# Prefetch of the first expert layer's output rows for the conformer, moved from the conformer's start to the end of the expert phase, with an earlier hT evacuation on the Vector engine

A Trainium2 kernel in raw Bass, reviewed for correctness before it was run.

## The reference

~~~python
import jax
import jax.numpy as jnp
from jax import lax
import numpy as np
D_MODEL = 1024
BATCH = 1
SEQ = 1024
DEPTH = 2
N_EVEN = (DEPTH + 1) // 2
N_ODD = DEPTH // 2
HEAD_DIM = 64
ATTN_HEADS = D_MODEL // (2 * HEAD_DIM)
ATTN_KV_HEADS = max(1, ATTN_HEADS // 4)
WINDOW = 128
ATTN_BLOCK = 128
SSM_D_INNER = D_MODEL // 2
SSM_HEAD_DIM = 64
SSM_HEADS = SSM_D_INNER // SSM_HEAD_DIM
SSM_GROUPS = 2
SSM_D_STATE = 128
SSM_CONV = 4
SSM_CHUNK = 128
SSM_CONV_CH = SSM_D_INNER + 2 * SSM_GROUPS * SSM_D_STATE
Q_COLS = ATTN_HEADS * HEAD_DIM
KV_COLS = ATTN_KV_HEADS * HEAD_DIM
MIX_WIDTH = Q_COLS + SSM_D_INNER
IN_COLS = Q_COLS + 2 * KV_COLS + SSM_D_INNER + SSM_CONV_CH + SSM_HEADS
CONV_CH = D_MODEL
CONV_KERNEL = 31
MOE_GROUPS = 4
MOE_EXPERTS_PER_GROUP = 8
MOE_EXPERTS = MOE_GROUPS * MOE_EXPERTS_PER_GROUP
MOE_TOP_K = 2
EXPERT_FF = D_MODEL // 2
MOE_BLOCK = 128
RMS_EPS = 1e-6
LN_EPS = 1e-5
kernel_name = 'hybrid_swa_ssd_conformer_hmoe'
def rms_norm(x, g):
    xf = x.astype(jnp.float32)
    y = xf * lax.rsqrt(jnp.mean(xf * xf, axis=-1, keepdims=True) + RMS_EPS)
    return (y * g.astype(jnp.float32)).astype(x.dtype)
def layer_norm(x, g, b):
    xf = x.astype(jnp.float32)
    mu = jnp.mean(xf, axis=-1, keepdims=True)
    var = jnp.mean(jnp.square(xf - mu), axis=-1, keepdims=True)
    y = (xf - mu) * lax.rsqrt(var + LN_EPS)
    return (y * g.astype(jnp.float32) + b.astype(jnp.float32)).astype(x.dtype)
def causal_depthwise_conv(x, w, b):
    k_width, ch = w.shape
    y = lax.conv_general_dilated(
        x, w[:, None, :].astype(x.dtype), window_strides=(1,), padding=[(k_width - 1, 0)],
        dimension_numbers=('NWC', 'WIO', 'NWC'), feature_group_count=ch)
    return y + b.astype(x.dtype)
def sliding_window_sink_attention(q, k, v, sinks):
    bsz, seq, n_heads, dh = q.shape
    n_kv = k.shape[2]
    rep = n_heads // n_kv
    blk = ATTN_BLOCK
    nb = seq // blk
    qb = q.reshape(bsz, nb, blk, n_kv, rep, dh)
    kb = k.reshape(bsz, nb, blk, n_kv, dh)
    vb = v.reshape(bsz, nb, blk, n_kv, dh)
    pad = ((0, 0), (1, 0), (0, 0), (0, 0), (0, 0))
    kk = jnp.concatenate([jnp.pad(kb, pad)[:, :-1], kb], axis=2)
    vv = jnp.concatenate([jnp.pad(vb, pad)[:, :-1], vb], axis=2)
    s = jnp.einsum('bnqkgd,bnskd->bnkgqs', qb, kk).astype(jnp.float32) * (dh ** -0.5)
    qi = jnp.arange(blk)[:, None]
    kj = jnp.arange(2 * blk)[None, :]
    rel = qi + blk - kj
    band = (rel >= 0) & (rel < WINDOW)
    real_key = (jnp.arange(nb)[:, None, None] > 0) | (kj >= blk)[None]
    mask = band[None] & real_key
    s = jnp.where(mask[None, :, None, None], s, -jnp.inf)
    sink = sinks.astype(jnp.float32).reshape(n_kv, rep)[None, None, :, :, None, None]
    m = jnp.maximum(jnp.max(s, axis=-1, keepdims=True), sink)
    p = jnp.exp(s - m)
    denom = jnp.sum(p, axis=-1, keepdims=True) + jnp.exp(sink - m)
    probs = (p / denom).astype(v.dtype)
    o = jnp.einsum('bnkgqs,bnskd->bnqkgd', probs, vv)
    return o.reshape(bsz, seq, n_heads * dh)
def ssd_chunked_scan(x, dt, a_coef, bm, cm):
    bsz, seq, n_heads, hp = x.shape
    n_groups, n_state = bm.shape[2], bm.shape[3]
    r = n_heads // n_groups
    lc = SSM_CHUNK
    nc = seq // lc
    xc = (x.astype(jnp.float32) * dt[..., None]).reshape(bsz, nc, lc, n_groups, r, hp)
    ac = (dt * a_coef).reshape(bsz, nc, lc, n_groups, r)
    bc = bm.astype(jnp.float32).reshape(bsz, nc, lc, n_groups, n_state)
    cc = cm.astype(jnp.float32).reshape(bsz, nc, lc, n_groups, n_state)
    a_cum = jnp.cumsum(ac, axis=2)
    seg = a_cum[:, :, :, None] - a_cum[:, :, None, :]
    tril = jnp.tril(jnp.ones((lc, lc), dtype=bool))[None, None, :, :, None, None]
    decay = jnp.exp(jnp.where(tril, seg, -jnp.inf))
    cb = jnp.einsum('bclgn,bcsgn->bclsg', cc, bc)
    y_diag = jnp.einsum('bclsgr,bcsgrp->bclgrp', cb[..., None] * decay, xc)
    decay_to_end = jnp.exp(a_cum[:, :, -1:] - a_cum)
    states = jnp.einsum('bclgn,bclgrp->bcgrpn', bc, decay_to_end[..., None] * xc)
    chunk_decay = jnp.exp(a_cum[:, :, -1])
    def step(h, inp):
        st, dec = inp
        return h * dec[..., None, None] + st, h
    h0 = jnp.zeros((bsz, n_groups, r, hp, n_state), jnp.float32)
    _, h_in = lax.scan(step, h0, (jnp.swapaxes(states, 0, 1), jnp.swapaxes(chunk_decay, 0, 1)))
    h_in = jnp.swapaxes(h_in, 0, 1)
    y_off = jnp.einsum('bclgn,bcgrpn->bclgrp', cc, h_in) * jnp.exp(a_cum)[..., None]
    return (y_diag + y_off).reshape(bsz, seq, n_heads, hp)
def mamba2_heads(z, xbc, dt, conv_w, conv_b, dt_bias, a_log, d_skip, out_norm_g):
    bsz, seq, _ = z.shape
    xbc = jax.nn.silu(causal_depthwise_conv(xbc, conv_w, conv_b))
    xs, bm, cm = jnp.split(xbc, [SSM_D_INNER, SSM_D_INNER + SSM_GROUPS * SSM_D_STATE], axis=-1)
    dt = jax.nn.softplus(dt.astype(jnp.float32) + dt_bias.astype(jnp.float32))
    a_coef = -jnp.exp(a_log.astype(jnp.float32))
    xh = xs.reshape(bsz, seq, SSM_HEADS, SSM_HEAD_DIM)
    y = ssd_chunked_scan(xh, dt, a_coef,
                         bm.reshape(bsz, seq, SSM_GROUPS, SSM_D_STATE),
                         cm.reshape(bsz, seq, SSM_GROUPS, SSM_D_STATE))
    y = y + d_skip.astype(jnp.float32)[:, None] * xh.astype(jnp.float32)
    y = y.reshape(bsz, seq, SSM_D_INNER) * jax.nn.silu(z.astype(jnp.float32))
    return rms_norm(y, out_norm_g).astype(z.dtype)
def attn_ssd_mixer(h, w_in, q_norm_g, k_norm_g, sinks, conv_w, conv_b, dt_bias, a_log, d_skip,
                   out_norm_g, w_out):
    bsz, seq, _ = h.shape
    proj = h @ w_in
    cuts = np.cumsum([Q_COLS, KV_COLS, KV_COLS, SSM_D_INNER, SSM_CONV_CH]).tolist()
    q, k, v, z, xbc, dt = jnp.split(proj, cuts, axis=-1)
    q = rms_norm(q.reshape(bsz, seq, ATTN_HEADS, HEAD_DIM), q_norm_g)
    k = rms_norm(k.reshape(bsz, seq, ATTN_KV_HEADS, HEAD_DIM), k_norm_g)
    v = v.reshape(bsz, seq, ATTN_KV_HEADS, HEAD_DIM)
    y_attn = sliding_window_sink_attention(q, k, v, sinks)
    y_ssm = mamba2_heads(z, xbc, dt, conv_w, conv_b, dt_bias, a_log, d_skip, out_norm_g)
    return jnp.concatenate([y_attn, y_ssm], axis=-1) @ w_out
def conformer_conv_module(h, w_pw1, b_pw1, w_dw, b_dw, ln_g, ln_b, w_pw2, b_pw2):
    u = h @ w_pw1 + b_pw1
    u = u[..., :CONV_CH] * jax.nn.sigmoid(u[..., CONV_CH:])
    u = causal_depthwise_conv(u, w_dw, b_dw)
    u = jax.nn.silu(layer_norm(u, ln_g, ln_b))
    return u @ w_pw2 + b_pw2
def hierarchical_moe(h, w_group, b_group, w_expert, b_expert, w_gate_up, w_down):
    bsz, seq, dm = h.shape
    n_tok = bsz * seq
    xt = h.reshape(n_tok, dm)
    g_logits = (xt @ w_group).astype(jnp.float32) + b_group.astype(jnp.float32)
    g_sel = jnp.argmax(g_logits, axis=-1)
    g_w = jnp.take_along_axis(jax.nn.softmax(g_logits, axis=-1), g_sel[:, None], axis=-1)[:, 0]
    e_all = (xt @ w_expert).astype(jnp.float32).reshape(n_tok, MOE_GROUPS, MOE_EXPERTS_PER_GROUP)
    e_all = e_all + b_expert.astype(jnp.float32)[None]
    e_logits = jnp.take_along_axis(e_all, g_sel[:, None, None], axis=1)[:, 0]
    top_v, top_i = lax.top_k(e_logits, MOE_TOP_K)
    gate = (g_w[:, None] * jax.nn.softmax(top_v, axis=-1)).reshape(-1)
    eid = (g_sel[:, None] * MOE_EXPERTS_PER_GROUP + top_i).reshape(-1)
    n_slots = n_tok * MOE_TOP_K
    tok = jnp.arange(n_slots) // MOE_TOP_K
    order = jnp.argsort(eid)
    eid_s, tok_s, gate_s = eid[order], tok[order], gate[order]
    counts = jnp.bincount(eid, length=MOE_EXPERTS)
    starts = jnp.cumsum(counts) - counts
    padded = (counts + MOE_BLOCK - 1) // MOE_BLOCK * MOE_BLOCK
    pends = jnp.cumsum(padded)
    pstarts = pends - padded
    row = pstarts[eid_s] + (jnp.arange(n_slots) - starts[eid_s])
    n_rows = n_slots + MOE_EXPERTS * MOE_BLOCK
    n_blocks = n_rows // MOE_BLOCK
    buf = jnp.zeros((n_rows, dm), h.dtype).at[row].set(xt[tok_s])
    block_expert = jnp.minimum(
        jnp.searchsorted(pends, jnp.arange(n_blocks) * MOE_BLOCK, side='right'), MOE_EXPERTS - 1)
    def expert_block(args):
        xb, e = args
        gu = xb @ w_gate_up[e]
        return (jax.nn.silu(gu[:, :EXPERT_FF]) * gu[:, EXPERT_FF:]) @ w_down[e]
    out = lax.map(expert_block, (buf.reshape(n_blocks, MOE_BLOCK, dm), block_expert))
    y_s = out.reshape(n_rows, dm)[row] * gate_s[:, None].astype(h.dtype)
    y = jnp.zeros((n_tok, dm), h.dtype).at[tok_s].add(y_s)
    return y.reshape(bsz, seq, dm)
def setup_inputs(seed: int = 0) -> dict:
    key = jax.random.key(seed)
    ks = iter(jax.random.split(key, 48))
    def nrm(shape, scale):
        return jax.random.normal(next(ks), shape, jnp.float32) * scale
    def gain(shape):
        return 1.0 + nrm(shape, 0.05)
    ne, no = N_EVEN, N_ODD
    u = jax.random.uniform(next(ks), (ne, SSM_HEADS), jnp.float32)
    dt0 = jnp.exp(u * (np.log(0.1) - np.log(0.001)) + np.log(0.001)).astype(jnp.float32)
    dt_bias = dt0 + jnp.log(-jnp.expm1(-dt0))
    a_log = jnp.log(jax.random.uniform(next(ks), (ne, SSM_HEADS), jnp.float32, 1.0, 16.0))
    return {
        'x': nrm((BATCH, SEQ, D_MODEL), 1.0),
        'mix_norm_g': gain((ne, D_MODEL)),
        'w_in': nrm((ne, D_MODEL, IN_COLS), D_MODEL ** -0.5),
        'q_norm_g': gain((ne, HEAD_DIM)),
        'k_norm_g': gain((ne, HEAD_DIM)),
        'attn_sinks': nrm((ne, ATTN_HEADS), 1.0),
        'ssm_conv_w': nrm((ne, SSM_CONV, SSM_CONV_CH), SSM_CONV ** -0.5),
        'ssm_conv_b': nrm((ne, SSM_CONV_CH), 0.02),
        'ssm_dt_bias': dt_bias,
        'ssm_a_log': a_log,
        'ssm_d': gain((ne, SSM_HEADS)),
        'ssm_out_norm_g': gain((ne, SSM_D_INNER)),
        'w_out': nrm((ne, MIX_WIDTH, D_MODEL), MIX_WIDTH ** -0.5),
        'conv_norm_g': gain((no, D_MODEL)),
        'conv_w_pw1': nrm((no, D_MODEL, 2 * CONV_CH), D_MODEL ** -0.5),
        'conv_b_pw1': nrm((no, 2 * CONV_CH), 0.02),
        'conv_w_dw': nrm((no, CONV_KERNEL, CONV_CH), CONV_KERNEL ** -0.5),
        'conv_b_dw': nrm((no, CONV_CH), 0.02),
        'conv_ln_g': gain((no, CONV_CH)),
        'conv_ln_b': nrm((no, CONV_CH), 0.02),
        'conv_w_pw2': nrm((no, CONV_CH, D_MODEL), CONV_CH ** -0.5),
        'conv_b_pw2': nrm((no, D_MODEL), 0.02),
        'moe_norm_g': gain((DEPTH, D_MODEL)),
        'moe_w_group': nrm((DEPTH, D_MODEL, MOE_GROUPS), D_MODEL ** -0.5),
        'moe_b_group': nrm((DEPTH, MOE_GROUPS), 0.01),
        'moe_w_expert': nrm((DEPTH, D_MODEL, MOE_EXPERTS), D_MODEL ** -0.5),
        'moe_b_expert': nrm((DEPTH, MOE_GROUPS, MOE_EXPERTS_PER_GROUP), 0.01),
        'moe_w_gate_up': nrm((DEPTH, MOE_EXPERTS, D_MODEL, 2 * EXPERT_FF), D_MODEL ** -0.5),
        'moe_w_down': nrm((DEPTH, MOE_EXPERTS, EXPERT_FF, D_MODEL), EXPERT_FF ** -0.5),
    }
def reference(x, mix_norm_g, w_in, q_norm_g, k_norm_g, attn_sinks, ssm_conv_w, ssm_conv_b,
              ssm_dt_bias, ssm_a_log, ssm_d, ssm_out_norm_g, w_out,
              conv_norm_g, conv_w_pw1, conv_b_pw1, conv_w_dw, conv_b_dw, conv_ln_g, conv_ln_b,
              conv_w_pw2, conv_b_pw2,
              moe_norm_g, moe_w_group, moe_b_group, moe_w_expert, moe_b_expert,
              moe_w_gate_up, moe_w_down):
    for layer in range(DEPTH):
        i = layer // 2
        if layer % 2 == 0:
            x = x + attn_ssd_mixer(rms_norm(x, mix_norm_g[i]), w_in[i], q_norm_g[i], k_norm_g[i],
                                   attn_sinks[i], ssm_conv_w[i], ssm_conv_b[i], ssm_dt_bias[i],
                                   ssm_a_log[i], ssm_d[i], ssm_out_norm_g[i], w_out[i])
        else:
            x = x + conformer_conv_module(rms_norm(x, conv_norm_g[i]), conv_w_pw1[i], conv_b_pw1[i],
                                          conv_w_dw[i], conv_b_dw[i], conv_ln_g[i], conv_ln_b[i],
                                          conv_w_pw2[i], conv_b_pw2[i])
        x = x + hierarchical_moe(rms_norm(x, moe_norm_g[layer]), moe_w_group[layer],
                                 moe_b_group[layer], moe_w_expert[layer], moe_b_expert[layer],
                                 moe_w_gate_up[layer], moe_w_down[layer])
    return x
_drawn_inputs = setup_inputs
def setup_inputs(seed=0):
    import zlib
    import numpy as np
    out = dict(_drawn_inputs(seed))
    spreads = {}
    factors = {'q_norm_g': 3.902,
     'k_norm_g': 2.784,
     'attn_sinks': 28.789,
     'conv_b_pw1': 2.983,
     'conv_ln_b': 4.027,
     'moe_b_group': 4.512,
     'moe_b_expert': 2.991,
     'conv_b_pw2': 2.735}
    for name, (base, spread) in spreads.items():
        noise = np.random.default_rng([zlib.crc32(name.encode()), seed]).standard_normal(out[name].shape)
        drawn = base * np.exp(spread * noise) if base else spread * noise
        out[name] = jnp.asarray(drawn.astype(out[name].dtype))
    for name, factor in factors.items():
        out[name] = (out[name] * factor).astype(out[name].dtype)
    return out
~~~

## The kernel before

This version passed the check below.

Parts that the change does not touch are left out, as marked.

~~~python
from contextlib import ExitStack
import math
import numpy as np
import concourse.bass as bass
import concourse.mybir as mybir
from concourse.alu_op_type import AluOpType as ALU
F32 = mybir.dt.float32
I32 = mybir.dt.int32
BF16 = mybir.dt.bfloat16
ACT = mybir.ActivationFunctionType
AX = mybir.AxisListType
P = 128
D = 1024
T = 1024
NT = T // P
KD = D // P
DH = 64
NH = 8
NKV = 2
NS = 8
DI = 512
CONV_CH = 1024
SCONV = 4
KC = CONV_CH // P
Q0, K0, DT0, Z0, X0 = 0, 512, 768, 776, 1288
IN_COLS = 2312
TAPS = 31
HALO = TAPS - 1
CT = D // P
NG, EG = 4, 8
NE = NG * EG
FF = 512
KF = FF // P
NR = NG + NE
NEG = -1.0e30
RMS_EPS = 1e-6
LN_EPS = 1e-5
MAX_OVER = NE
TB = 32
FIXED, FULL, LARGE = 2, 2, 14
XB, YB = 3, 6
TURNS, LAST_FULL = 12, 18
SQUARED_EARLY = 6
LOGITS_EARLY = (0, 3)
# ... lines 45 to 52 left out
CAP = capacities()
# ... lines 54 to 58 left out
            assert self.n == self.per, (self.n, self.per)
        self.base, self.n = turn * self.per, 0
    def __call__(self, ins):
        self.n += 1
        ins.then_inc(self.sem, 1)
        self.eng.wait_ge(self.sem, self.base + self.n)
def at(i, n=1):
    return bass.ds(i, n)
def wait(eng, sem, value):
    if not (isinstance(value, int) and value <= 0):
        eng.wait_ge(sem, value)
def semaphores(nc, ctx, suffix=""):
    made = []
    def clear():
        numbers = sorted(s.num for s in made)
        with nc.Block() as block:
            @block.gpsimd
            def _(pool):
                first = 0
                for n in range(1, len(numbers) + 1):
                    if n == len(numbers) or numbers[n] != numbers[n - 1] + 1:
                        pool.sem_clear(range(numbers[first], numbers[n - 1] + 1))
                        first = n
    ctx.callback(clear)
    def make(name):
        made.append(ctx.enter_context(nc.semaphore(name + suffix)))
        return made[-1]
    return make
class Trunk:
    def __init__(self, nc, ins, out):
        self.nc, self.i, self.out = nc, ins, out
    def build(self):
        nc = self.nc
        with ExitStack() as ctx:
            self.ctx = ctx
            sb = lambda name, shape, dt=F32: ctx.enter_context(nc.sbuf_tensor(name, shape, dt))
            self.x = sb("x_res", [P, NT, D])
            self.ident = sb("ident", [P, P])
            self.upper = sb("upper", [P, P])
            self.ones = sb("ones", [P, P])
            self.mhalf = sb("mhalf", [P, 16])
            self.ps = ctx.enter_context(nc.psum_tensor("ps", [P, 8, 512], F32))
            self.rows_loaded = ctx.enter_context(nc.semaphore("rows_loaded"))
            self.router_loaded = ctx.enter_context(nc.semaphore("router_loaded"))
            self.w_loaded = [ctx.enter_context(nc.semaphore(f"w_loaded{p}_")) for p in range(2)]
            self.token_slot = nc.dram_tensor("token_slot", (MAX_OVER * P, 1), I32).ap()
            self.hbuf = nc.dram_tensor("h_rows", (T, D), F32).ap()
            self.ybuf = nc.dram_tensor("y_rows", (2 * T, D), F32).ap()
            self.dma_sems = [{n: ctx.enter_context(nc.semaphore(f"{n}_{layer}")) for n in (
                "table_made", "gathered0", "gathered1", "gathered2", "stored0", "stored1", "stored2", "stored3", "stored4", "stored5",
                "over_gathered", "over_stored", "gu_loaded0", "wd_loaded0")} for layer in range(2)]
            self.w_router = [sb("w_router", [P, KD, NR])] * 2
            self.b_router = [sb("b_router", [P, NR])] * 2
            self.g_moe = [sb("g_moe", [P, KD])] * 2
            self.g_exp = [sb("g_exp", [P, KD])] * 2
            self.m_ss, self.m_rstd = sb("m_ss", [P, NT]), sb("m_rstd", [P, NT])
            self.early_gu = sb("early_gu", [P, CT * (HALO + T)])
            self.early_wd = sb("early_wd", [P, KF * D])
            self.c_rows = sb("c_rows", [P, D // 2])
            self.logits = self.c_rows[:, 0:NT * NR].rearrange("p (i n) -> p i n", i=NT)
            mixer(self)
            self.gates = sb("gates", [P, 2, NT])
            moe(self, 0)
            conformer(self)
            moe(self, 1)
def first_gate_up(k):
    return k.early_gu[:, 0:KD * 2 * FF].rearrange("p (k n) -> p k n", k=KD)
def first_down(k):
    return k.early_wd[:, :].rearrange("p (k n) -> p k n", k=KF)
def load_first_gate_up(k, sp, layer):
    sp.dma_start(first_gate_up(k), k.i["moe_w_gate_up"][layer, 0].rearrange("(p k) n -> p k n", p=P)).then_inc(k.dma_sems[layer]["gu_loaded0"], 16)
def load_first_down(k, sp, layer):
    sp.dma_start(first_down(k), k.i["moe_w_down"][layer, 0].rearrange("(p k) n -> p k n", p=P)).then_inc(k.dma_sems[layer]["wd_loaded0"], 16)
def conformer_w(k):
    return [k.early_wd[:, 2 * KD * P * n:2 * KD * P * (n + 1)].rearrange("p (a k n) -> p a k n", a=2, k=KD) for n in range(2)]
def load_conformer_w(k, sp, c, p):
    wa, wg = conformer_w(k)
    w = k.i["conv_w_pw1"].rearrange("a (k p) n -> p (a k) n", p=P)
    sp.dma_start(wg[:, p, :, :], w[:, :, D + c * P:D + c * P + P]).then_inc(k.w_loaded[p], 16)
    sp.dma_start(wa[:, p, :, :], w[:, :, c * P:c * P + P]).then_inc(k.w_loaded[p], 16)
def load_router(k, sp, n):
    I = k.i
    with k.nc.allow_non_contiguous_dma(reason="router weights and a gain by channel"):
        sp.dma_start(k.w_router[n][:, :, 0:NG], I["moe_w_group"][n].rearrange("(k p) n -> p k n", p=P)).then_inc(k.router_loaded, 16)
        sp.dma_start(k.w_router[n][:, :, NG:NR], I["moe_w_expert"][n].rearrange("(k p) n -> p k n", p=P)).then_inc(k.router_loaded, 16)
        sp.dma_start(k.g_moe[n][:], I["moe_norm_g"][n].rearrange("(k p) -> p k", p=P)).then_inc(k.router_loaded, 16)
        sp.dma_start(k.g_exp[n][:], I["moe_norm_g"][n].rearrange("(p k) -> p k", k=KD)).then_inc(k.router_loaded, 16)
        sp.dma_start(k.b_router[n][:, 0:NG], I["moe_b_group"][n].partition_broadcast(P)).then_inc(k.router_loaded, 16)
        sp.dma_start(k.b_router[n][:, NG:NR], I["moe_b_expert"][n].rearrange("g e -> (g e)").partition_broadcast(P)).then_inc(k.router_loaded, 16)
def mixer(k):
    nc, x, ident, upper, ones, mhalf, ps = k.nc, k.x, k.ident, k.upper, k.ones, k.mhalf, k.ps
    I = k.i
    G_IN, CONV_B, CONV_W, G_SSM, G_QK, ROWS = 0, 1, 2, 6, 7, 8
    with ExitStack() as ctx:
        sb = lambda name, shape, dt=F32: ctx.enter_context(nc.sbuf_tensor(name, shape, dt))
        sem = semaphores(nc, ctx)
        w_in = sb("w_in_sb", [P, KD, Z0])
        w_z = k.early_wd[:, :].rearrange("p (k n) -> p k n", k=KD)
# ... lines 157 to 240 left out
        def turns(eng, turn):
# ... lines 242 to 247 left out
            turn(NT - 1, 1, False, False, NT // 2 - 1)
        block = ctx.enter_context(nc.Block())
        @block.sync
        def _(sp):
# ... lines 252 to 272 left out
        def _(pool):
# ... lines 274 to 354 left out
            TURN_LINKS_POOL = 3
# ... lines 356 to 484 left out
        def _(dve):
            def normalise(c, p):
                dve.tensor_scalar(hn[:, :].unsqueeze(1), x[:, at(c), :], rstd[:, at(c)], None, ALU.mult).then_inc(hn_ready, 1)
            def hT_evacuate(c, p):
                dve.wait_ge(hn_turned, c + 1)
                for half in range(2):
# ... lines 491 to 526 left out
            dve.wait_ge(par_ready, 2)
            hT_evacuate(0, 0)
            qk_norm(0)
            convolve(0, 0, 0)
            dve.wait_ge(x1_projected, 1)
            dve.wait_ge(rstd_ready, 2)
            normalise(1, 1)
            hT_evacuate(1, 1)
            convolve(0, 0, 1)
            halo(0, 0)
            dve.wait_ge(rstd_ready, 3)
            dve.wait_ge(small_loaded, 16 * 4)
            BEFORE, TURN = 0, 15
# ... lines 540 to 569 left out
            def turn(c, p, nxt, nxt2, it):
                link.base, link.n = c * TURN + BEFORE, 0
                if nxt and not (isinstance(c, int) and c == 0):
                    hT_evacuate(c + 1, 1 - p)
                dve.wait_ge(qk_turned, c + 1)
                dve.tensor_scalar(qT[:], ps[:, S4, :].rearrange("p (j q) -> p j q", j=4), par[:, 0, G_QK:G_QK + 1], DH ** -0.5, ALU.mult, ALU.mult).then_inc(qT_ready, 1)
# ... lines 576 to 811 left out
def moe(k, layer):
    nc, x, ident, upper, ones, mhalf, ps, I = k.nc, k.x, k.ident, k.upper, k.ones, k.mhalf, k.ps, k.i
    PAD = 1 << 16
    EARLY = LOGITS_EARLY[layer]
    w_router, b_router, g_moe, gates = k.w_router[layer], k.b_router[layer], k.g_moe[layer], k.gates
    g_exp = k.g_exp[layer]
    blocks_of = [(q, tl) for q in range(NE) for tl in range(CAP[q] // TB)]
    first_of = [next(n for n, b in enumerate(blocks_of) if b[0] == q) for q in range(NE)]
    last_of = [first_of[q] + CAP[q] // TB - 1 for q in range(NE)]
    NB = len(blocks_of)
    NSORT = NE - FIXED
    OVER = (NE - 1) % 3
    with ExitStack() as ctx:
        sb = lambda name, shape, dt=F32: ctx.enter_context(nc.sbuf_tensor(f"{name}{layer}", shape, dt))
        sem = semaphores(nc, ctx, str(layer))
        wgu12, wd12 = sb("wgu", [P, 2, KD, 2 * FF]), sb("wd", [P, 2, KF, D])
        wgu = [first_gate_up(k), wgu12[:, 0, :, :], wgu12[:, 1, :, :]]
        wd = [first_down(k), wd12[:, 0, :, :], wd12[:, 1, :, :]]
        third = [wgu[2].rearrange("p k n -> p (k n)"), wd[2].rearrange("p k n -> p (k n)")]
# ... lines 831 to 849 left out
        L = k.logits
# ... lines 851 to 864 left out
        E, W = early([P, NT, NE], 1), early([P, NT, NE], 1)
        M = early([P, 2, NT, NE], 1)
# ... lines 867 to 882 left out
        V = early([P, 2 * NT, NE])
        R = early([P, 2 * NT, P])
# ... lines 885 to 913 left out
        fold_ready, chosen, v_ready = sem("fold_ready"), sem("chosen"), sem("m_v_ready")
        over_ready, padded, table_made = sem("over_ready"), sem("padded"), k.dma_sems[layer]["table_made"]
        dve_link, pool_link = sem("m_dve_link"), sem("m_pool_link")
        gu_loaded = [k.dma_sems[layer]["gu_loaded0"]] + [sem(f"gu_loaded{p}_") for p in range(1, 3)]
        wd_loaded = [k.dma_sems[layer]["wd_loaded0"]] + [sem(f"wd_loaded{p}_") for p in range(1, 3)]
        zeroed = sem("zeroed")
        gathered = [k.dma_sems[layer][f"gathered{n}"] for n in range(XB)]
        stored = [k.dma_sems[layer][f"stored{n}"] for n in range(YB)]
        turned, xT_ready, gu_done, silu_ready, hh_ready = sem("e_turned"), sem("xT_ready"), sem("gu_done"), sem("silu_ready"), sem("hh_ready")
        hhT_ready, d_done, y_ready = sem("hhT_ready"), sem("d_done"), sem("e_y_ready")
        o_gathered, o_stored = k.dma_sems[layer]["over_gathered"], k.dma_sems[layer]["over_stored"]
        o_idx, o_index, o_turned, o_xT, o_gu, o_silu, o_hh, o_d, o_y, o_w = (sem(n) for n in (
            "o_idx", "o_index", "o_turned", "o_xT", "o_gu", "o_silu", "o_hh", "o_d", "o_y", "o_w"))
        waited, sp_waited = sem("e_waited"), sem("sp_waited")
        if layer == 1:
            y_loaded = [sem(f"y_loaded{i}_") for i in range(NT)]
            x_sum, out_done = sem("x_sum"), sem("out_done")
        w_gu = I["moe_w_gate_up"][layer].rearrange("e (p k) n -> e p k n", p=P)
        w_down = I["moe_w_down"][layer].rearrange("e (p k) n -> e p k n", p=P)
        y_quarters = k.ybuf.rearrange("t (g n) -> (t g) n", g=4)
        LOGITS, TABLE, RANKS, TOTALS, SPREAD = 4, 5, 6, 7, 0
        TRN, GU, Y = 0, 2, 6
        GATE, UP, DOWN = 2, 3, 4
# ... lines 937 to 940 left out
        def turns_over(eng, turn):
            n = eng.value_load(n_over[0:1, 0:1], min_val=0, max_val=MAX_OVER)
            with eng.If(n > 0):
                with eng.Fori(0, n) as j:
                    turn(j)
        block = ctx.enter_context(nc.Block())
        @block.sync
        def _(sp):
            sp.wait_ge(consts, 1)
            sp.dma_start(k.token_slot.rearrange("(p n) a -> p (n a)", p=P), pad[:]).then_inc(padded, 16)
            load_down(sp, 1, 1)
            for n in range(2):
                sp.wait_ge(h_stored[n], 16 * NT // 4)
            load_gate_up(sp, 1, 1)
            sp.wait_ge(order_ready, 1)
            for q in range(FIXED, NE):
                e = sp.value_load(order[0:1, q:q + 1], min_val=0, max_val=NE - 1)
                if q == 2:
                    sp.wait_ge(y_index, 1)
                else:
                    sp.wait_ge(gu_done, last_of[q - 3] + 1)
                load_gate_up(sp, e, q % 3)
                if q == 2:
                    sp.wait_ge(over_ready, 1)
                else:
                    sp.wait_ge(d_done, last_of[q - 3] + 1)
                load_down(sp, e, q % 3)
            if layer == 0:
                load_conformer_rows(k, sp)
                sp.wait_ge(d_done, last_of[NE - 2] + 1)
                for c in range(2):
                    load_conformer_w(k, sp, c, c)
            sp.wait_ge(gu_done, NB)
            sp.wait_ge(d_done, NB)
            for n in range(YB):
                sp.wait_ge(stored[n], 16 * len(range(n, NB, YB)))
            sp.wait_ge(table_made, 16 * 2 * NT)
            sp.wait_ge(over_ready, 1)
            def over(j):
                sp.dma_start(over_slot[:], k.token_slot[bass.ds(j * P, P), :]).then_inc(o_idx, 16)
                e = sp.value_load(over_expert[0:1, at(j)], min_val=0, max_val=NE - 1)
                sp.dma_start(wgu[OVER], w_gu[at(e)].rearrange("a p k n -> p (a k) n")).then_inc(o_w, 16)
                sp.dma_start(wd[OVER], w_down[at(e)].rearrange("a p k n -> p (a k) n")).then_inc(o_w, 16)
                sp.wait_ge(o_stored, j * 16 + 16)
                sp.sem_inc(sp_waited, 1)
            turns_over(sp, over)
            if layer == 1:
                for i in range(NT):
                    for j in range(2):
                        sp.dma_start(wgu[j][:, i, :], k.ybuf.rearrange("(j p n) d -> j p n d", j=2, n=NT)[j, :, i, :]).then_inc(y_loaded[i], 16)
                for i in range(NT):
                    sp.wait_ge(x_sum, 2 * i + 2)
                    sp.dma_start(k.out[0, i * P:(i + 1) * P, :], x[:, i, :]).then_inc(out_done, 16)
                sp.wait_ge(out_done, 16 * NT)
        @block.scalar
        def _(act):
            junk = y[:, 0:4, :].rearrange("p a n -> p (a n)")
            for i in range(SQUARED_EARLY, NT):
                if i > SQUARED_EARLY:
                    act.wait_ge(squared, i - SQUARED_EARLY)
                act.activation(junk, x[:, i, :], ACT.Square, accum_out=ss[:, i:i + 1]).then_inc(squared, 1)
            for i in range(NT):
                if i == SQUARED_EARLY:
                    act.wait_ge(rstd_ready, 1)
                if i >= 4 and i % 2 == 0:
                    act.wait_ge(h_stored[i // 2 % 2], 16 * (i // 4))
                act.activation(h[:, i % 4, :].rearrange("q (k p) -> q k p", k=KD), x[:, i, :].rearrange("q (p k) -> q k p", k=KD),
                               ACT.Copy, scale=rstd[:, i:i + 1]).then_inc(h_ready, 1)
                if i % 2:
                    act.wait_ge(h_ready, i + 1)
                    act.dma_start(h_rows[:, i - 1:i + 1, :], h[:, i % 4 - 1:i % 4 + 1, :]).then_inc(h_stored[i // 2 % 2], 16)
            act.wait_ge(ge_in, 1)
            act.activation(ge[:], ge[:], ACT.Exp).then_inc(ge_out, 1)
            act.wait_ge(ex_in, 1)
            act.activation(ex[:], ex[:], ACT.Exp).then_inc(ex_out, 1)
            def y_evacuate(n):
                act.wait_ge(d_done, n + 1)
                if n >= YB:
                    act.wait_ge(stored[n % YB], 16 * (n // YB))
                act.activation(y[:, n % YB, :], ps[:, Y + n % 2, 0:D // 4], ACT.Copy).then_inc(y_ready, 1)
            for n in range(NB):
                act.wait_ge(gu_done, n + 1)
                if n >= 2:
                    act.wait_ge(hh_ready, n - 1)
                act.activation(sg[:, n % 2, :], ps[:, GU + n % 2, 0:P], ACT.Silu).then_inc(silu_ready, 1)
                if n >= 1:
                    y_evacuate(n - 1)
            y_evacuate(NB - 1)
            def over(j):
                act.wait_ge(o_gu, j + 1)
                act.activation(over_sg, ps[:, GATE, :], ACT.Silu).then_inc(o_silu, 1)
# ... lines 1032 to 1037 left out
        def _(pool):
# ... lines 1039 to 1041 left out
            if not EARLY:
                pool.wait_ge(k.router_loaded, 16 * 6 * (layer + 1))
                pool.tensor_tensor(w_router[:, :, :], w_router[:, :, :], g_moe[:, :].unsqueeze(2).to_broadcast([P, KD, NR]), ALU.mult).then_inc(scaled, 1)
            late = slice(SQUARED_EARLY, NT)
# ... lines 1046 to 1116 left out
            def over(j):
# ... lines 1118 to 1123 left out
                pool.sem_inc(waited, 1)
                pool.indirect_dma_start(out=k.ybuf, out_offset=bass.IndirectOffsetOnAxis(ap=over_slot[:, 0:1], axis=0),
                                        in_=over_y, in_offset=None, bounds_check=last_row,
                                        oob_is_err=False).then_inc(o_stored, 16)
# ... lines 1128 to 1234 left out
        def _(dve):
# ... lines 1236 to 1254 left out
            G = L[:, :, 0:NG]
# ... lines 1256 to 1410 left out
            turns_over(dve, over)
            for i in range(NT if layer == 1 else 0):
                dve.wait_ge(y_loaded[i], 32)
                for j in range(2):
                    stt(out=x[:, i, :], in0=wgu[j][:, i, :], scalar=gates[:, j, i:i + 1], in1=x[:, i, :],
# ... lines 1416 to 1418 left out
C_GAIN, C_BA, C_BG, C_BDW, C_LNG, C_LNB, C_ROWS = TAPS, TAPS + 1, TAPS + 2, TAPS + 3, TAPS + 4, TAPS + 5, TAPS + 6
def load_conformer_rows(k, sp):
    I = k.i
# ... lines 1422 to 1426 left out
def conformer(k):
    nc, x, ident, mhalf, ps, I = k.nc, k.x, k.ident, k.mhalf, k.ps, k.i
    HALF = T // 2
    HT = NT // 2
    HS = 15
    STREAM = T // 2
    PAIRS = 16
    SPLIT = (0, 1, CT - 1)
    UNIT_AT = ([(0, 0), (1, 0)] + [(c, h) for c in range(2, CT - 1) for h in range(2)]
               + [(CT - 1, 0), (CT - 1, 1), (0, 1), (1, 1)])
    UNITS = len(UNIT_AT)
    PIECES = ([(0, 0, STREAM // 2), (1, 0, STREAM // 2)] + [(c, 0, STREAM) for c in range(2, CT - 1)]
              + [(CT - 1, 0, STREAM // 2), (CT - 1, STREAM // 2, STREAM), (0, STREAM // 2, STREAM), (1, STREAM // 2, STREAM)])
    FIRST_HALF_PIECES = CT
    NP = len(PIECES)
    ADDED_OF = {n: 4 if PIECES[n][2] - PIECES[n][1] == STREAM else 3 for n in range(NP) if n not in (FIRST_HALF_PIECES - 1, NP - 1)}
    ADDED = max(ADDED_OF.values())
    added_taps = lambda n: ADDED_OF.get(n, 0)
    added_pieces = sorted(ADDED_OF)
    added_before = lambda n: sum(added_taps(m) for m in range(n))
    units_for = lambda n: 1 + max(i for i, (c, h) in enumerate(UNIT_AT) if c == PIECES[n][0] and STREAM // 2 * h < PIECES[n][2])
    steps = lambda n: 2 + PAIRS + 1 + (PAIRS - 1 - added_taps(n) - 1) + (PAIRS - added_taps(n) - 1)
    steps_to = lambda n: sum(steps(m) for m in range(n))
    visit_of = [sum(UNIT_AT[i][0] != UNIT_AT[i - 1][0] for i in range(1, n + 1)) for n in range(UNITS)]
    VISITS = visit_of[-1] + 1
    channels_of = [UNIT_AT[visit_of.index(v)][0] for v in range(VISITS)]
    units_to = [max(n for n in range(UNITS) if visit_of[n] == v) + 1 for v in range(VISITS)]
    with ExitStack() as ctx:
        sb = lambda name, shape, dt=F32: ctx.enter_context(nc.sbuf_tensor(name, shape, dt))
        sem = semaphores(nc, ctx)
        w_pw2 = sb("w_pw2", [P, KD, D])
        conv = sb("conv", [P, CT, T])
        hT = sb("c_hT", [P, KD, T])
        u = k.early_gu[:, 0:2 * CT * (HS + STREAM)].rearrange("p (s c t) -> p s c t", s=2, c=CT)
        wa, wg = conformer_w(k)
        par = sb("par", [P, CT, C_ROWS])
        gs = sb("gs", [P, CT, PAIRS])
        ss, rstd = sb("c_ss", [P, NT]), sb("c_rstd", [P, NT])
        sig = sb("sig", [P, 2, HALF])
        prod = sb("prod", [P, ADDED, T])
        acc = sb("acc", [P, 2, STREAM])
        dd = sb("dd", [P, 2, HS + STREAM])
        stats, mv = sb("stats", [P, NT, 2, 6]), sb("mv", [P, NT, 2])
        rs, nb = sb("rs", [P, NT]), sb("nb", [P, NT])
        scale = prod[:, 0, 0:2 * P].rearrange("p (a t) -> p a t", a=2)
        y0, y1 = conv, w_pw2
        y_rows = k.ybuf.rearrange("(j p n) d -> j p n d", j=2, n=NT)
        tile_squared, tile_rstd = sem("c_tile_squared"), sem("c_tile_rstd")
        un_of = lambda i: hT[:, 4 * (i % 2):4 * (i % 2) + 4, 256:512]
        yT_of = lambda i: hT[:, :, P * (i % 2):P * (i % 2) + P]
        by_stream = lambda ap: ap.rearrange("p (s t) -> p s t", s=2)
        in_turn = lambda ap: ap.rearrange("p (t s) -> p s t", s=2)
        hT_tile = lambda j, i: by_stream(hT[:, j, HALF * (i // HT):HALF * (i // HT) + HALF])[:, :, P // 2 * (i % HT):P // 2 * (i % HT) + P // 2]
        rows_turned, par_ready, x_sum, squared, rstd_ready, scale_ready = (sem(n) for n in (
            "rows_turned", "par_ready", "c_x_sum", "c_squared", "c_rstd_ready", "c_scale_ready"))
        y_loaded = [sem(f"c_y_loaded{i}_") for i in range(NT)]
        turned, hT_low, hT_high, pool_link = sem("c_turned"), sem("hT_low"), sem("hT_high"), sem("c_pool_link")
        w_loaded = k.w_loaded
        pw2_loaded, zeroed, gs_ready = sem("pw2_loaded"), sem("c_zeroed"), sem("gs_ready")
        gate_done, lin_done, sig_ready, gated = sem("gate_done"), sem("lin_done"), sem("sig_ready"), sem("gated")
        tapped, conv_ready = sem("tapped"), sem("conv_ready")
        prod_ready, added = sem("prod_ready"), sem("added")
        turned1, stats_ready, mv_ready, nb_ready = sem("turned1"), sem("stats_ready"), sem("mv_ready"), sem("nb_ready")
        un_ready, biased, turned2, yT_ready, pw2_done, x_added = (sem(n) for n in (
            "un_ready", "biased", "turned2", "c_yT_ready", "pw2_done", "c_x_added"))
        r_scaled, r_turned, r_copied, r_done, r_kept = sem("r_scaled"), sem("r_turned"), sem("r_copied"), sem("r_done"), sem("r_kept")
        EARLY = LOGITS_EARLY[1]
        w_router, g_moe = k.w_router[1], k.g_moe[1]
        rT = [sig[:, :, :].rearrange("p a (k t) -> p (a k) t", t=P), prod[:, 0, :].rearrange("p (k t) -> p k t", t=P),
              acc[:, :, :].rearrange("p a (k t) -> p (a k) t", t=P)]
        block = ctx.enter_context(nc.Block())
        GATE, LIN, TURN1, TURN2 = 0, 1, 4, 6
        BACK, R_TURN, R_LOGITS = 0, 2, 3
        PARAM = 3
        @block.sync
        def _(sp):
            for i in range(NT):
                sp.dma_start(y0[:, i, :], y_rows[0, :, i, :]).then_inc(y_loaded[i], 16)
                sp.dma_start(y1[:, i, :], y_rows[1, :, i, :]).then_inc(y_loaded[i], 16)
            sp.wait_ge(x_sum, 2 * NT)
            sp.dma_start(w_pw2[:, :, :], I["conv_w_pw2"].rearrange("a (k p) n -> p (a k) n", p=P)).then_inc(pw2_loaded, 16)
            for v in range(2, VISITS):
                sp.wait_ge(lin_done, units_to[v - 2])
                load_conformer_w(k, sp, channels_of[v], v % 2)
                if v == CT // 2:
                    load_router(k, sp, 1)
            sp.wait_ge(lin_done, UNITS)
            load_first_down(k, sp, 1)
            sp.wait_ge(prod_ready, 2 * added_before(NP))
            sp.wait_ge(conv_ready, 2 * NP)
            load_first_gate_up(k, sp, 1)
        @block.tensor
        def _(pe):
            def turn_x(i):
                pe.wait_ge(scale_ready, i + 1)
                if i >= 2:
                    pe.wait_ge(hT_low, i - 1)
                    pe.wait_ge(hT_high, 4 * (i - 1))
                for j in range(KD):
                    mm = pe.matmul(ps[:, TURN1 + 2 * (i % 2) + j // 4, (j % 4) * P:(j % 4 + 1) * P], x[:, i, j * P:(j + 1) * P], scale[:, i % 2, :],
                                   start=True, stop=True)
                mm.then_inc(turned, 1)
            def project_gate(n):
                h, p = UNIT_AT[n][1], visit_of[n] % 2
                pe.wait_ge(w_loaded[p], 32 * (visit_of[n] // 2 + 1))
                if n:
                    pe.wait_ge(sig_ready, n)
                for j in range(KD):
                    mm = pe.matmul(ps[:, GATE, :], wg[:, p, j, :], hT[:, j, HALF * h:HALF * h + HALF], start=(j == 0), stop=(j == KD - 1))
                mm.then_inc(gate_done, 1)
            def project_lin(n):
                h, p = UNIT_AT[n][1], visit_of[n] % 2
                if n >= 2:
                    pe.wait_ge(gated, n - 1)
                for j in range(KD):
                    mm = pe.matmul(ps[:, LIN + n % 2, :], wa[:, p, j, :], hT[:, j, HALF * h:HALF * h + HALF], start=(j == 0), stop=(j == KD - 1))
                mm.then_inc(lin_done, 1)
            def turn_conv(i):
                pieces = FIRST_HALF_PIECES if i < HT else NP
                pe.wait_ge(conv_ready, 2 * pieces)
                pe.wait_ge(added, 16 * added_before(pieces))
                if i:
                    pe.wait_ge(un_ready, 2 * i)
# ... lines 1550 to 1626 left out
        def _(act):
# ... lines 1628 to 1638 left out
            def spread(i):
# ... lines 1640 to 1642 left out
                act.activation(by_stream(scale[:, i % 2, :]), in_turn(ident[:]), ACT.Copy, scale=rstd[:, i:i + 1]).then_inc(scale_ready, 1)
            def hT_evacuate(i):
                act.wait_ge(turned, i + 1)
                for j in range(4, KD):
# ... lines 1647 to 1680 left out
            PRODUCTS_BEHIND = {1: (0,), 3: (1,), 5: (2,), 7: (3,), 9: (4,), 11: (5,), 13: (6,)}
            for i in range(NT):
# ... lines 1683 to 1685 left out
                if i >= 2:
                    hT_evacuate(i - 2)
            spread(NT - 1)
            act.wait_ge(squared, NT)
            sigmoid(0)
            hT_evacuate(NT - 2)
            hT_evacuate(NT - 1)
            for n in range(1, UNITS):
                sigmoid(n)
# ... lines 1695 to 1712 left out
        def _(pool):
# ... lines 1714 to 1729 left out
            ROWS_AT = {(FIRST_HALF_PIECES, 0): 0, (FIRST_HALF_PIECES, 2): 1, (FIRST_HALF_PIECES + 1, 0): 2}
# ... lines 1731 to 1749 left out
        def _(dve):
            def combine(i):
                dve.wait_ge(y_loaded[i], 32)
                for j, rows_of in enumerate((y0, y1)):
                    if j:
                        dve.wait_ge(x_sum, 2 * i + 1)
                    dve.scalar_tensor_tensor(out=x[:, i, :], in0=rows_of[:, i, :], scalar=k.gates[:, j, i:i + 1], in1=x[:, i, :],
                                             op0=ALU.mult, op1=ALU.add).then_inc(x_sum, 1)
            def hT_evacuate(i):
                dve.wait_ge(turned, i + 1)
                dve.tensor_tensor(hT[:, 0:4, HALF * (i // HT):HALF * (i // HT) + HALF].rearrange("p j (s t) -> p j s t", s=2)[:, :, :, P // 2 * (i % HT):P // 2 * (i % HT) + P // 2],
# ... lines 1761 to 1784 left out
            GATE_AT = {(1, 30): 2, (2, 12): 4, (2, 34): 5, (3, 12): 6, (3, 34): 7, (4, 12): 8, (4, 34): 9, (5, 12): 10, (5, 34): 11,
                       (6, 12): 12, (6, 34): 13, (7, 20): 14, (8, 8): 15}
            STATS_AT = {(8, 4): 0, (8, 38): 1, (9, 40): 2, (10, 36): 3}
            KEEP_AT = {(10, 14): (0, 0), (10, 33): (0, 1)}
            ADD_AT = {(9, 16): (0, 0), (9, 34): (0, 1), (10, 8): (1, 0), (10, 28): (1, 1)}
# ... lines 1790 to 1798 left out
            def convolve(n):
                c, k0, k1 = PIECES[n]
                base, width = steps_to(n), k1 - k0
                even, odd = u[:, 0, c, :], u[:, 1, c, :]
                sums, out = [acc[:, p, 0:width] for p in range(2)], [in_turn(conv[:, c, 2 * k0:2 * k1])[:, s, :] for s in range(2)]
                dve.wait_ge(gated, units_for(n))
                if n:
                    dve.wait_ge(conv_ready, 2 * n)
                    dve.wait_ge(prod_ready, 2 * added_before(n))
                low, high = max(HS, k0), HS + k1
                dve.tensor_tensor(dd[:, 0, low:high], odd[:, low - 1:high - 1], even[:, low:high], ALU.subtract).then_inc(tapped, 1)
                dve.tensor_tensor(dd[:, 1, low:high], odd[:, low:high], even[:, low:high], ALU.subtract).then_inc(tapped, 1)
                for q in range(PAIRS):
                    src, w = even[:, q + k0:q + k1], gs[:, c, q:q + 1]
                    if q == 0:
                        ins = dve.tensor_scalar(sums[0], src, w, par[:, c, C_BDW:C_BDW + 1], ALU.mult, ALU.add)
                    elif q == 1:
                        ins = dve.tensor_scalar(sums[1], src, w, None, ALU.mult)
                    else:
                        dve.wait_ge(tapped, base + 2 + q - 1)
                        ins = dve.scalar_tensor_tensor(out=sums[q % 2], in0=src, scalar=w, in1=sums[q % 2], op0=ALU.mult, op1=ALU.add)
                    ins.then_inc(tapped, 1)
                    between(n, 2 + q)
                dve.wait_ge(tapped, base + 2 + PAIRS)
                dve.tensor_tensor(sums[0], sums[0], sums[1], ALU.add).then_inc(tapped, 1)
                taps = [PAIRS - 1 - added_taps(n), PAIRS - added_taps(n)]
                step = 2 + PAIRS + 1
                for r in range(taps[1]):
                    for s in range(2):
                        if r < taps[s]:
                            q = r + 1 - s
                            dve.wait_ge(tapped, base + 2 + PAIRS + 1 + (2 * r + s - 1 - (r == taps[0]) if r else 0))
                            ins = dve.scalar_tensor_tensor(out=out[s], in0=dd[:, s, q + k0:q + k1], scalar=par[:, c, 2 * q - 1 + s:2 * q + s],
                                                           in1=out[s] if r else sums[0], op0=ALU.mult, op1=ALU.add)
                            ins.then_inc(conv_ready if r == taps[s] - 1 else tapped, 1)
                            step += 1
                            between(n, step - 1)
            for i in range(NT):
                combine(i)
                if i == 1:
                    dve.wait_ge(par_ready, 2)
                    pairs = par[:, :, 1:TAPS].rearrange("p c (q a) -> p c q a", a=2)
                    dve.tensor_copy(gs[:, :, 0:1], par[:, :, 0:1]).then_inc(gs_ready, 1)
                    dve.tensor_tensor(gs[:, :, 1:PAIRS], pairs[:, :, :, 0], pairs[:, :, :, 1], ALU.add).then_inc(gs_ready, 1)
                if i >= 3:
                    hT_evacuate(i - 3)
            hT_evacuate(NT - 3)
            dve.wait_ge(zeroed, 2)
            dve.wait_ge(gs_ready, 2)
            gate(0)
            hT_evacuate(NT - 2)
            hT_evacuate(NT - 1)
            convolve(0)
            gate(1)
            convolve(1)
            gate(3)
            for n in range(2, NP):
                convolve(n)
            for i in range(2, NT):
                if i > 2 and i + 1 < NT and i + 1 != HT:
                    statistics(i + 1)
                add_to_x(i, 0)
                if i <= EARLY:
                    keep_rows(i - 1, 0)
                add_to_x(i, 1)
                if i <= EARLY:
                    keep_rows(i - 1, 1)
                if i + 1 == HT:
                    statistics(HT)
                if i == EARLY + 2:
                    dve.wait_ge(r_done, EARLY)
                    dve.tensor_copy(k.logits[:, 0:EARLY, :].rearrange("p i n -> p (i n)"), ps[:, R_LOGITS, 0:EARLY * NR]).then_inc(r_kept, 1)
INPUTS = ["x", "mix_norm_g", "w_in", "q_norm_g", "k_norm_g", "attn_sinks", "ssm_conv_w", "ssm_conv_b",
          "ssm_dt_bias", "ssm_a_log", "ssm_d", "ssm_out_norm_g", "w_out", "conv_norm_g", "conv_w_pw1",
          "conv_b_pw1", "conv_w_dw", "conv_b_dw", "conv_ln_g", "conv_ln_b", "conv_w_pw2", "conv_b_pw2",
          "moe_norm_g", "moe_w_group", "moe_b_group", "moe_w_expert", "moe_b_expert", "moe_w_gate_up",
          "moe_w_down"]
def kernel(**inputs):
    import concourse.bacc as bacc
    from concourse.bass_utils import run_bass_kernel_spmd
    nc = bacc.Bacc("TRN2", target_bir_lowering=False, num_devices=1, dynamic_dma_scratch_size=8192)
    arrays, aps = {}, {}
    for name in INPUTS:
        a = np.ascontiguousarray(inputs[name])
        arrays[f"in_{name}"] = a
        aps[name] = nc.dram_tensor(f"in_{name}", a.shape, mybir.dt.from_np(a.dtype), kind="ExternalInput").ap()
    out = nc.dram_tensor("out", (1, T, D), F32, kind="ExternalOutput").ap()
    Trunk(nc, aps, out).build()
    r = run_bass_kernel_spmd(nc, [arrays], core_ids=[0])
    return r.results[0]["out"]
~~~

## The change

The conformer begins by adding the two expert output rows of each token to the residual, and its loads from `ybuf` used to start only after the expert phase had closed. The change issues those sixteen loads from the sync engine at the end of `moe(k, 0)`, so that they fly across the phase boundary. They go into the halves of `wgu12`, whose space `w_pw2` and `conv` take over in the conformer. Their semaphores move to `Trunk` as `c_y_loaded`. With rows arriving sooner, the Vector engine evacuates transposed tile `i - 2` instead of `i - 3` in each trip.

~~~diff
--- before.py
+++ after.py
@@ -99,8 +99,9 @@
             self.mhalf = sb("mhalf", [P, 16])
             self.ps = ctx.enter_context(nc.psum_tensor("ps", [P, 8, 512], F32))
             self.rows_loaded = ctx.enter_context(nc.semaphore("rows_loaded"))
             self.router_loaded = ctx.enter_context(nc.semaphore("router_loaded"))
+            self.c_y_loaded = [ctx.enter_context(nc.semaphore(f"c_y_loaded{i}_")) for i in range(NT)]
             self.w_loaded = [ctx.enter_context(nc.semaphore(f"w_loaded{p}_")) for p in range(2)]
             self.token_slot = nc.dram_tensor("token_slot", (MAX_OVER * P, 1), I32).ap()
             self.hbuf = nc.dram_tensor("h_rows", (T, D), F32).ap()
             self.ybuf = nc.dram_tensor("y_rows", (2 * T, D), F32).ap()
@@ -983,8 +984,12 @@
                 sp.dma_start(wd[OVER], w_down[at(e)].rearrange("a p k n -> p (a k) n")).then_inc(o_w, 16)
                 sp.wait_ge(o_stored, j * 16 + 16)
                 sp.sem_inc(sp_waited, 1)
             turns_over(sp, over)
+            if layer == 0:
+                for i in range(NT):
+                    for j in range(2):
+                        sp.dma_start(wgu12[:, 1 - j, i, :], k.ybuf.rearrange("(j p n) d -> j p n d", j=2, n=NT)[j, :, i, :]).then_inc(k.c_y_loaded[i], 16)
             if layer == 1:
                 for i in range(NT):
                     for j in range(2):
                         sp.dma_start(wgu[j][:, i, :], k.ybuf.rearrange("(j p n) d -> j p n d", j=2, n=NT)[j, :, i, :]).then_inc(y_loaded[i], 16)
@@ -1469,18 +1474,17 @@
         stats, mv = sb("stats", [P, NT, 2, 6]), sb("mv", [P, NT, 2])
         rs, nb = sb("rs", [P, NT]), sb("nb", [P, NT])
         scale = prod[:, 0, 0:2 * P].rearrange("p (a t) -> p a t", a=2)
         y0, y1 = conv, w_pw2
-        y_rows = k.ybuf.rearrange("(j p n) d -> j p n d", j=2, n=NT)
         tile_squared, tile_rstd = sem("c_tile_squared"), sem("c_tile_rstd")
         un_of = lambda i: hT[:, 4 * (i % 2):4 * (i % 2) + 4, 256:512]
         yT_of = lambda i: hT[:, :, P * (i % 2):P * (i % 2) + P]
         by_stream = lambda ap: ap.rearrange("p (s t) -> p s t", s=2)
         in_turn = lambda ap: ap.rearrange("p (t s) -> p s t", s=2)
         hT_tile = lambda j, i: by_stream(hT[:, j, HALF * (i // HT):HALF * (i // HT) + HALF])[:, :, P // 2 * (i % HT):P // 2 * (i % HT) + P // 2]
         rows_turned, par_ready, x_sum, squared, rstd_ready, scale_ready = (sem(n) for n in (
             "rows_turned", "par_ready", "c_x_sum", "c_squared", "c_rstd_ready", "c_scale_ready"))
-        y_loaded = [sem(f"c_y_loaded{i}_") for i in range(NT)]
+        y_loaded = k.c_y_loaded
         turned, hT_low, hT_high, pool_link = sem("c_turned"), sem("hT_low"), sem("hT_high"), sem("c_pool_link")
         w_loaded = k.w_loaded
         pw2_loaded, zeroed, gs_ready = sem("pw2_loaded"), sem("c_zeroed"), sem("gs_ready")
         gate_done, lin_done, sig_ready, gated = sem("gate_done"), sem("lin_done"), sem("sig_ready"), sem("gated")
@@ -1499,11 +1503,8 @@
         BACK, R_TURN, R_LOGITS = 0, 2, 3
         PARAM = 3
         @block.sync
         def _(sp):
-            for i in range(NT):
-                sp.dma_start(y0[:, i, :], y_rows[0, :, i, :]).then_inc(y_loaded[i], 16)
-                sp.dma_start(y1[:, i, :], y_rows[1, :, i, :]).then_inc(y_loaded[i], 16)
             sp.wait_ge(x_sum, 2 * NT)
             sp.dma_start(w_pw2[:, :, :], I["conv_w_pw2"].rearrange("a (k p) n -> p (a k) n", p=P)).then_inc(pw2_loaded, 16)
             for v in range(2, VISITS):
                 sp.wait_ge(lin_done, units_to[v - 2])
@@ -1839,11 +1840,10 @@
                     dve.wait_ge(par_ready, 2)
                     pairs = par[:, :, 1:TAPS].rearrange("p c (q a) -> p c q a", a=2)
                     dve.tensor_copy(gs[:, :, 0:1], par[:, :, 0:1]).then_inc(gs_ready, 1)
                     dve.tensor_tensor(gs[:, :, 1:PAIRS], pairs[:, :, :, 0], pairs[:, :, :, 1], ALU.add).then_inc(gs_ready, 1)
-                if i >= 3:
-                    hT_evacuate(i - 3)
-            hT_evacuate(NT - 3)
+                if i >= 2:
+                    hT_evacuate(i - 2)
             dve.wait_ge(zeroed, 2)
             dve.wait_ge(gs_ready, 2)
             gate(0)
             hT_evacuate(NT - 2)
~~~

## The check

The check is the build for the chip, then a run in the instruction-level simulator with its race detector on. The run must end, and the outputs must be finite and agree with the reference within bounds. The ways it can end:

A. it passes
B. a data race: two accesses to the same memory (SBUF, PSUM or DRAM) that nothing orders, a PSUM bank conflict among them
C. a semaphore race: a wait that different increments can meet, or an increment or clear that is not ordered with a wait and can change what the wait sees
D. deadlock or hang: instructions wait on each other for ever, whether the build finds the cycle, the simulator stops, or the run times out
E. NaN or inf turns up in an output or on the way
F. wrong values: finite, but they differ from the reference by more than the check allows
G. a read of memory that was never written or still holds another tile's data, or an access out of bounds
H. the build refuses the kernel: no space, an operand or instruction that the hardware rules do not allow, or a check of the builder such as low-precision accumulation
I. the chip stops the program with an error

## The review, before the run

**Placement of the rows (least trusted).** The DMA writes through the handle `wgu0` and the conformer reads through `conv` and `w_pw2`.
- `wgu12` is the first SBUF allocation in `moe`, `[P, 2, KD, 2 * FF]`, 64 KiB per partition.
- `w_pw2` and then `conv` are the first two in `conformer`, 32 KiB each. `gates` is allocated before both phases, so a stack allocator gives both the same base.
- Hence `wgu12[:, 0]` is `w_pw2` (y1) and `wgu12[:, 1]` is `conv` (y0). The index `1 - j` sends j=0 to `conv` and j=1 to `w_pw2`, as `y0, y1 = conv, w_pw2` needs. Row `i` sits at `i * 1024` floats in all three.
- Two things could break this: an allocator that does not return the same base, or a simulator that tracks the owner of bytes by handle. Nothing visible shows either, but no visible code carries data across handles this way. `early_gu` and `early_wd` are Trunk tensors.

**Earlier users of `wgu12`.** `sp.wait_ge(gu_done, NB)` covers every regular gate/up matmul, including slot 2's last expert, 29. The sort scratch in `third` must already be dead before expert 2 loads there.
- The overflow path uses slot `OVER = 31 % 3 = 1`. Each turn on SP ends with `sp.wait_ge(o_stored, j * 16 + 16)`, after gather, matmuls, evacuation and scatter. Any overflow scratch in slot 2 is finished by the same chain.

**`ybuf` contents.** SP waits for each of the six `stored[n]` at its full count, `16 * len(range(n, NB, YB))`, and for `o_stored` inside the loop. Layer 1 loads `ybuf` at the same point with the same access pattern. Layer 1's later scatters come after `y_loaded`, then DVE, then the block end.

**Semaphores.** Each `c_y_loaded[i]` gets two DMAs of 16, and `combine` waits for 32. Only layer 0 issues them, so no value accumulates. They are outside the list that `clear()` resets, so the `moe` teardown cannot clear one in flight. `w_loaded` already crosses the same boundary with DMAs outstanding. The conformer no longer creates the same names. Eight more live semaphores in the mixer and the expert phases look affordable against the 256 on the core, of which some are reserved.

**Reuse in the conformer.** `w_pw2` is loaded after `x_sum >= 2 * NT`, so after both reads of every tile, and those reads follow the prefetch. `conv` is written by DVE only after all combines. The other users of the 64 KiB are unchanged.

**Evacuation order.** The loop now evacuates tiles 0..5 at i = 2..7, and tiles 6 and 7 follow outside it. That is eight in order, with the separate `hT_evacuate(NT - 3)` correctly removed.
- At trip i, DVE needs `turned >= i - 1`, so PE must have turned tile i-2.
- That needs `spread(i - 2)`. The trailing `spread(NT - 1)` indicates that ACT does it in its trip i-1, needing x only through tile i-1. DVE has already combined tile i.
- PE's `hT_low >= i - 3` for that tile was met in DVE's trip i-2, and `hT_high` comes from ACT's earlier trips. No cycle.
- `par_ready` is waited for at i == 1, before the first evacuation at i == 2.
- The Square scratch appears to be `sig`, judging by `act.wait_ge(squared, NT)` before `sigmoid(0)`, so earlier writes to `hT` meet no reader.
- PSUM tiles alternate between banks 4–5 and 6–7, and PE waits for both evacuators before reuse.

**Shapes and numerics.** Both DMA sides are `[128, 1024]` fp32. The arithmetic and its order are unchanged.

Chances: A 0.66, B 0.07, C 0.02, D 0.03, E 0.03, F 0.04, G 0.11, H 0.03, I 0.01.

Forecast: A

## The result

The version read memory that it had not written, or went out of bounds.

~~~text
RuntimeError: Attempt to read data for sbuf tensor conv (id: 106) accessed memory that's potentially conflicting with
  - wgu0 (line 826, 
~~~

## The repair

A later version passed the same check. Against the failing version:

~~~diff
--- before.py
+++ after.py
@@ -113,18 +113,19 @@
             self.g_moe = [sb("g_moe", [P, KD])] * 2
             self.g_exp = [sb("g_exp", [P, KD])] * 2
             self.m_ss, self.m_rstd = sb("m_ss", [P, NT]), sb("m_rstd", [P, NT])
             self.early_gu = sb("early_gu", [P, CT * (HALO + T)])
             self.early_wd = sb("early_wd", [P, KF * D])
             self.c_rows = sb("c_rows", [P, D // 2])
             self.logits = self.c_rows[:, 0:NT * NR].rearrange("p (i n) -> p i n", i=NT)
             mixer(self)
             self.gates = sb("gates", [P, 2, NT])
+            self.pair = sb("pair", [P, 2, KD, 2 * FF])
             moe(self, 0)
             conformer(self)
             moe(self, 1)
 def first_gate_up(k):
     return k.early_gu[:, 0:KD * 2 * FF].rearrange("p (k n) -> p k n", k=KD)
 def first_down(k):
     return k.early_wd[:, :].rearrange("p (k n) -> p k n", k=KF)
 def load_first_gate_up(k, sp, layer):
     sp.dma_start(first_gate_up(k), k.i["moe_w_gate_up"][layer, 0].rearrange("(p k) n -> p k n", p=P)).then_inc(k.dma_sems[layer]["gu_loaded0"], 16)
@@ -819,19 +820,19 @@
     blocks_of = [(q, tl) for q in range(NE) for tl in range(CAP[q] // TB)]
     first_of = [next(n for n, b in enumerate(blocks_of) if b[0] == q) for q in range(NE)]
     last_of = [first_of[q] + CAP[q] // TB - 1 for q in range(NE)]
     NB = len(blocks_of)
     NSORT = NE - FIXED
     OVER = (NE - 1) % 3
     with ExitStack() as ctx:
         sb = lambda name, shape, dt=F32: ctx.enter_context(nc.sbuf_tensor(f"{name}{layer}", shape, dt))
         sem = semaphores(nc, ctx, str(layer))
-        wgu12, wd12 = sb("wgu", [P, 2, KD, 2 * FF]), sb("wd", [P, 2, KF, D])
+        wgu12, wd12 = k.pair, sb("wd", [P, 2, KF, D])
         wgu = [first_gate_up(k), wgu12[:, 0, :, :], wgu12[:, 1, :, :]]
         wd = [first_down(k), wd12[:, 0, :, :], wd12[:, 1, :, :]]
         third = [wgu[2].rearrange("p k n -> p (k n)"), wd[2].rearrange("p k n -> p (k n)")]
         behind = [k.early_gu[:, KD * 2 * FF + NE * n:KD * 2 * FF + NE * (n + 1)] for n in range(7)]
         used = [0, 0]
         def early(shape, b=0):
             n = math.prod(shape[1:])
             flat = third[b][:, used[b]:used[b] + n]
             used[b] += n
@@ -1453,20 +1454,19 @@
     steps = lambda n: 2 + PAIRS + 1 + (PAIRS - 1 - added_taps(n) - 1) + (PAIRS - added_taps(n) - 1)
     steps_to = lambda n: sum(steps(m) for m in range(n))
     visit_of = [sum(UNIT_AT[i][0] != UNIT_AT[i - 1][0] for i in range(1, n + 1)) for n in range(UNITS)]
     VISITS = visit_of[-1] + 1
     channels_of = [UNIT_AT[visit_of.index(v)][0] for v in range(VISITS)]
     units_to = [max(n for n in range(UNITS) if visit_of[n] == v) + 1 for v in range(VISITS)]
     with ExitStack() as ctx:
         sb = lambda name, shape, dt=F32: ctx.enter_context(nc.sbuf_tensor(name, shape, dt))
         sem = semaphores(nc, ctx)
-        w_pw2 = sb("w_pw2", [P, KD, D])
-        conv = sb("conv", [P, CT, T])
+        w_pw2, conv = k.pair[:, 0, :, :], k.pair[:, 1, :, :]
         hT = sb("c_hT", [P, KD, T])
         u = k.early_gu[:, 0:2 * CT * (HS + STREAM)].rearrange("p (s c t) -> p s c t", s=2, c=CT)
         wa, wg = conformer_w(k)
         par = sb("par", [P, CT, C_ROWS])
         gs = sb("gs", [P, CT, PAIRS])
         ss, rstd = sb("c_ss", [P, NT]), sb("c_rstd", [P, NT])
         sig = sb("sig", [P, 2, HALF])
         prod = sb("prod", [P, ADDED, T])
         acc = sb("acc", [P, 2, STREAM])
~~~

## Which parts matter

Each of these was run through the same check:

- only the part of the repair at lines 122 to 122 (from `moe(self, 0)`) of the failing version: was refused by the build ("AssertionError: ran out of SBUF while allocating tensor wd0 (dt.float32[128, 2, 4, 1024]); need 32768B, have 1920B (base=227424, top=229344) /   line 1887, in kernel: Trunk(nc, aps, out).build() /   line 123, in build: moe(self, 0)")
- the repair without its part at lines 828 to 828 (from `wgu12, wd12 = sb("wgu", [P, 2, KD, 2 * FF]), sb("wd", [P, 2, KF, D])`) of the failing version: was refused by the build ("AssertionError: ran out of SBUF while allocating tensor wd0 (dt.float32[128, 2, 4, 1024]); need 32768B, have 1920B (base=227424, top=229344) /   line 1886, in kernel: Trunk(nc, aps, out).build() /   line 123, in build: moe(self, 0)")
- the repair without its part at lines 1462 to 1463 (from `w_pw2 = sb("w_pw2", [P, KD, D])`) of the failing version: was refused by the build ("AssertionError: ran out of SBUF while allocating tensor c_hT (dt.float32[128, 8, 1024]); need 32768B, have 1920B (base=227424, top=229344) /   line 1887, in kernel: Trunk(nc, aps, out).build() /   line 124, in build: conformer(self)")

## Why

The rows are written through one tensor and read through another that occupies the same bytes.

At the end of layer 0's expert phase the sync engine runs `sp.dma_start(wgu12[:, 1 - j, i, :], ...)`. `wgu12` is the tensor named `wgu0`, allocated inside the `ExitStack` of `moe`; line 826 of the message is the `sb` lambda there. That stack closes, and `conformer` allocates `w_pw2` and `conv`. `combine(0)` waits `dve.wait_ge(y_loaded[i], 32)` and, with j = 0, reads `rows_of[:, i, :]`, where `y0, y1 = conv, w_pw2`. That is the first read of `conv` in the printed Vector code.

No printed write through `conv` comes before it: the change removed `sp.dma_start(y0[:, i, :], ...)`. The simulator still counts those bytes as `wgu0`'s and refuses the read. The earlier version passed because load and read both went through `conv` and `w_pw2`.

The addresses do coincide. The refused builds give `base=227424` at `wd0`, just after `pair` and `wgu0`, and the same base at `c_hT`, just after `pair`, `w_pw2` and `conv`. Subtracting 65536 B twice leaves 96352 in both cases. With no `pair`, `wgu0` and `w_pw2` therefore both start at 96352, and `wgu12[:, 1]` and `conv` at 129120, if no padding intervenes. The fault is ownership, not a wrong address.

The repair allocates one tensor, `self.pair = sb("pair", [P, 2, KD, 2 * FF])`, in `Trunk`, which stays open over all later phases. `wgu12` becomes `k.pair`, and `w_pw2, conv = k.pair[:, 0, :, :], k.pair[:, 1, :, :]` become views of it. Writer and reader now name the same tensor, so the owner does not change between them.

The partial runs show that, once `pair` is allocated, both of the other pieces are needed for the repair to build; no run left out the allocation alone, but both of those pieces name `k.pair`. The allocation alone, or the repair without the `wgu12` part, leaves two 64 KiB tensors before `wd0`; the build needs 32768 B and has 1920 B. Without the `w_pw2, conv` part, the same shortage appears at `c_hT`. All three runs stop at the build, so none of them tests the read. That the shared ownership removes the message rests on the whole repair passing.

The repair does more than quiet the check. It turns a coincidence of two allocations into a stated layout whose lifetime covers the DMAs in flight. It leaves the bytes, the waits and the arithmetic as they were.

The moved `c_y_loaded` semaphores and the earlier `hT_evacuate(i - 2)` have nothing to do with the fault: the repair keeps both, and that version passed.

The message is cut off after `wgu0 (line 826,`, so further conflicting tensors may have been listed. It names no trip.

## On a chip

Probably no harm for this layout, because the Trainium skill's page "SBUF — State Buffer" describes an operand as a start address with steps and counts, with no owning tensor, and `y_loaded` orders the read after both DMAs. The equal addresses come from the refused builds' arithmetic, and no chip run is shown. A later allocation that moved either base would make the same code read other bytes.

## The review in hindsight

The review named the cause and then forecast the wrong letter. Under "Placement of the rows (least trusted)" it wrote that the change could break on "a simulator that tracks the owner of bytes by handle", followed by "Nothing visible shows either". It gave G 0.11 and A 0.66. Its address arithmetic was sound, and the later builds agree with it, but the forecast rested on it while the question of ownership stayed open.

The code offered stronger evidence than the review took from it. The early expert and conformer weights cross a phase boundary through `early_gu` and `early_wd`, which belong to `Trunk` and are read as views of the same tensor. Layer 1 loads its rows into `wgu[j]` and reads them from `wgu[j]`. The removed code loaded into `y0` and `y1`, which `combine` reads.

The review saw the contrast, writing "no visible code carries data across handles this way", but gave it little weight. Outcome G as listed includes a read of memory that "still holds another tile's data", and following the first reader leads there: in the printed code after the change, nothing writes through `conv` before `combine(0)` reads it.

The checks of semaphore counts and evacuation order held, since the repaired version keeps those lines and passes.

## What to carry to other kernels

When a load moves to before a phase boundary, check that the tensor it writes through is the tensor the consumer reads through; equal addresses and a correct semaphore did not satisfy this simulator. For each first read in the new phase, find a write through the same allocation. If data must cross the boundary, allocate one tensor whose lifetime covers both phases and take views of it on both sides. Replace the old allocations in the same edit, since keeping either side's old copy ran out of SBUF here.
